# A change to a kernel

A Trainium2 kernel in Tile. Each change is traced through the code before it is run; then its result is given, and at the end why.

## The inputs

From the reference program:

~~~python
D_MODEL = 2048
BATCH = 1
SEQ = 256
DEPTH = 2
MIX_WIDTH = D_MODEL
HY_WIDTH = MIX_WIDTH // 2
HY_ORDER = 2
HY_DIRS = 2
HY_EMB = 33
HY_BANDS = (HY_EMB - 1) // 2
HY_FFN = 64
HY_RATE_MIN = 3.07
HY_RATE_MAX = 15.35
SHORT_CONV = 3
GLA_WIDTH = MIX_WIDTH - HY_WIDTH
GLA_HEADS = 4
GLA_DK = GLA_WIDTH // (2 * GLA_HEADS)
GLA_DV = GLA_WIDTH // GLA_HEADS
GLA_RANK = 16
GLA_TAU = 16.0
GLA_CHUNK = 64
RW_HEAD = 64
RW_HEADS = D_MODEL // RW_HEAD
RW_DECAY_LORA = 96
RW_ICLR_LORA = 96
RW_GATE_LORA = 256
RW_LOG_DECAY_MAX = 0.606531
RW_GN_EPS = 64e-5
D_FF = 4 * D_MODEL
NORM_EPS = 1e-6
N_EVEN = (DEPTH + 1) // 2
N_ODD = DEPTH // 2
PROJ_SPLITS = (3 * HY_WIDTH, GLA_HEADS * GLA_DK, GLA_HEADS * GLA_DK, GLA_WIDTH, GLA_WIDTH, GLA_RANK, GLA_RANK)
IN_WIDTH = sum(PROJ_SPLITS)
kernel_name = 'hybrid_hyena_gla_rwkv7_encoder'
_first_inputs = setup_inputs
~~~

The reference program's inputs, by name, type and shape:

~~~text
x: float32 [1, 256, 2048]
c: float32 [1, 2048]
mix_norm_g: float32 [1, 2048]
mix_ada_w: float32 [1, 2048, 6144]
mix_ada_b: float32 [1, 6144]
ab_w_in: float32 [1, 2048, 6176]
ab_w_out: float32 [1, 2048, 2048]
hy_conv_w: float32 [1, 3, 3072]
hy_conv_b: float32 [1, 3072]
hy_ffn_w1: float32 [1, 33, 64]
hy_ffn_b1: float32 [1, 64]
hy_freq1: float32 [1, 64]
hy_ffn_w2: float32 [1, 64, 64]
hy_ffn_b2: float32 [1, 64]
hy_freq2: float32 [1, 64]
hy_ffn_w3: float32 [1, 64, 4096]
hy_decay: float32 [1, 4096]
hy_skip: float32 [1, 2, 1024]
gla_up: float32 [1, 2, 16, 512]
gla_up_b: float32 [1, 2, 512]
gla_norm_g: float32 [1, 1024]
tm_norm_g: float32 [1, 2048]
tm_ada_w: float32 [1, 2048, 6144]
tm_ada_b: float32 [1, 6144]
rw_mu: float32 [1, 6, 2048]
rw_w_r: float32 [1, 2048, 2048]
rw_w_k: float32 [1, 2048, 2048]
rw_w_v: float32 [1, 2048, 2048]
rw_w0: float32 [1, 2, 2048]
rw_w1: float32 [1, 2, 2048, 96]
rw_w2: float32 [1, 2, 96, 2048]
rw_a0: float32 [1, 2, 2048]
rw_a1: float32 [1, 2, 2048, 96]
rw_a2: float32 [1, 2, 96, 2048]
rw_g1: float32 [1, 2048, 256]
rw_g2: float32 [1, 256, 2048]
rw_k_k: float32 [1, 2048]
rw_k_a: float32 [1, 2048]
rw_r_k: float32 [1, 32, 64]
rw_gn_g: float32 [1, 2048]
rw_gn_b: float32 [1, 2048]
rw_w_o: float32 [1, 2048, 2048]
ffn_norm_g: float32 [2, 2048]
ffn_ada_w: float32 [2, 2048, 6144]
ffn_ada_b: float32 [2, 6144]
ffn_w1: float32 [2, 2048, 8192]
ffn_w2: float32 [2, 8192, 2048]
final_norm_g: float32 [2048]
~~~

## The kernel

This version passes the check below. Parts that the changes do not touch are left out, as marked.

~~~python
import math
from itertools import chain
from contextlib import ExitStack, nullcontext
import numpy as np
import concourse.bass as bass
from concourse import mybir
F32 = mybir.dt.float32
F32R = mybir.dt.float32r
AF = mybir.ActivationFunctionType
ALU = mybir.AluOpType
AX = mybir.AxisListType
PSUM = bass.MemoryType.PSUM
P = 128
T = 256
D = 2048
KT = D // P
NB = 512
KG = 4
FF = 8192
EPS = 1e-6
SUBS = ("mix", "f0", "tm", "f1")
FX, FN, NU, XD = 2, 3, 0, 4
PT = ("0111111", "0111")
RHY, RGL, RWO, RF0, RF1 = 2.4, 2, 0.6, 1.2, 0.8
HA, HB, HN, HT = 1000, 1000, 0, 0
LG, MK, XS, TB, DU, RP, IB, L1, MP, AP = 2, 7, 4, 0, -8.0, 1, 3, 0, 3, 5
W1, W2 = 2, 2
BG, IV, CH, MT, B0, B1, M0, M1, LD = (10, 10, 10, 10, 10, 10, 10, 10, 10, 5, 5, 5, 5, 5, 5, 5, 5, 5), 12, 7, (5, 5, 5, 5, 5, 5, 5, 5, 5, 5, 5, 2, 3, 2, 3, 2, 3, 2), 3, 14, 6, 6, 6
PK = 8
RH, ZZ = (0, 2.4, 2, 2), 0
NF, F1, TF = 2, 2, 0
PR, PQ = 'mppp', 'mppp'
RE, VE = 0, 0
QM = "sp"
FQ, NA = (0, 2), 0
TK, HK, HS, DV = 4, 0, 4, -12.0
def _weight_blocks(w):
    k, n = w.shape
    return w.reshape(k // (KG * P), KG, P, n // NB, NB).transpose(3, 0, 2, 1, 4)
def _cols(v):
    return np.asarray(v).reshape(-1, P).T
class _Pack:
    def __init__(self):
        self.parts, self.at, self.n = [], {}, 0
    def add(self, name, a):
        full = np.zeros((P, a.shape[1]), np.float32)
        full[: a.shape[0]] = a
        self.parts.append(full)
        self.at[name] = (self.n, a.shape[1])
        self.n += a.shape[1]
    def array(self):
        return np.concatenate(self.parts, axis=1)
# ... lines 53 to 66 left out
    tiles = lambda a: np.concatenate(np.split(a, a.shape[0] // P, axis=0), axis=1).astype(np.float32)
# ... lines 68 to 73 left out
def _block_tri(c, strict, rev):
    i = np.arange(P)
    same = (i[:, None] // c) == (i[None, :] // c)
    d = i[None, :] - i[:, None]
    if rev:
        d = -d
    return (same & (d > 0 if strict else d >= 0)).astype(np.float32)
def _gla_constants():
    o = {}
    for d in range(2):
        m = _block_tri(64, False, d == 1)
        o[f"tri{d}"] = m / 16.0
        o[f"gm{d}"] = m
    return o
def _rwkv_constants():
    o = {}
    for d in range(2):
        st = _block_tri(64, True, d == 1)
        inc = _block_tri(64, False, d == 1)
        o[f"cum{d}"] = np.concatenate([st, inc], axis=1) * np.float32(-0.606531)
        st64, inc64 = st[:64, :64], inc[:64, :64]
        z = np.zeros((64, 64), np.float32)
        top = np.concatenate([z, inc64], axis=1)
        bot = np.concatenate([st64, inc64], axis=1)
        o[f"mm{d}"] = np.concatenate([bot, top] if d else [top, bot], axis=0)
    lower = np.tril(np.ones((64, 64), np.float32), -1)
    o["nm"] = np.concatenate([lower, lower], axis=0)
    h = np.arange(P) // 64
    o["bo"] = (h[:, None] == h[None, :]).astype(np.float32)
    return o
def layout(i):
    a = {}
    a["x"] = np.asarray(i["x"])[0]
    rows = lambda w: np.asarray(w).T.reshape(3 * KT, P, 2, D // 2)
    a["ada_mix"] = rows(i["mix_ada_w"][0])
    a["ada_f0"] = rows(i["ffn_ada_w"][0])
# ... lines 110 to 150 left out
    for n in ("rw_gn_g", "rw_gn_b"):
        pk.add(n, _cols(np.asarray(i[n])[0]))
    pk.add("rw_r_k", np.asarray(i["rw_r_k"])[0].reshape(KT, P).T)
    for j in range(6):
        pk.add(f"mu{j}", _cols(np.asarray(i["rw_mu"])[0, j]))
    pk.add("kk", _cols(np.asarray(i["rw_k_k"])[0]))
    pk.add("ka", _cols(np.asarray(i["rw_k_a"])[0]))
    a["pv"] = pk.array()
    rk = _Pack()
    rk1 = _Pack()
    for n, v in _rwkv_constants().items():
        (rk1 if n[:3] in ("cum", "nm") else rk).add(n, v)
    a["rc"], a["rc1"] = rk.array(), rk1.array()
    for n in "rkv":
        a[f"rw_{n}"] = _weight_blocks(np.asarray(i[f"rw_w_{n}"])[0])
    a["rw_o"] = _weight_blocks(np.asarray(i["rw_w_o"])[0])
    l1, l2 = np.asarray(i["rw_w1"])[0], np.asarray(i["rw_a1"])[0]
    lo = np.concatenate([l1[0], l1[1], l2[0], l2[1], np.asarray(i["rw_g1"])[0]], axis=1)
    a["rw_lo"] = lo.reshape(8, 2, P, 640).transpose(0, 2, 1, 3)
    up = []
    for w, b in (("rw_w2", "rw_w0"), ("rw_a2", "rw_a0")):
        w, b = np.asarray(i[w])[0], np.asarray(i[b])[0]
        for d in range(2):
            up.append(np.concatenate([w[d], b[d][None]], axis=0))
    a["rw_up"] = np.stack(up, axis=1).reshape(97, 4, 8, T).transpose(2, 0, 1, 3)
    a["rw_g2"] = np.asarray(i["rw_g2"])[0].reshape(2, P, 4, NB).transpose(2, 1, 0, 3)
    hk = _Pack()
    for n in ("hy_ffn_b1", "hy_freq1", "hy_ffn_b2", "hy_freq2"):
        hk.add(n, np.asarray(i[n])[0][:, None])
    hk.add("hy_w1", np.asarray(i["hy_ffn_w1"])[0])
    hk.add("hy_w2", np.asarray(i["hy_ffn_w2"])[0])
# ... lines 182 to 185 left out
    a["hc"] = hk.array()
    a["fg"] = np.asarray(i["final_norm_g"]).reshape(1, D)
    a = {k: np.ascontiguousarray(v, dtype=v.dtype) for k, v in a.items()}
    return a, {**pk.at, "hc": hk.at, "rc": rk.at, "rc1": rk1.at}
class Build:
    def __init__(self, ctx, tc, A, out, at, stages=None, dbg=None):
        self.ctx, self.tc, self.nc, self.A, self.out, self.at = ctx, tc, tc.nc, A, out, at
        self.stages = stages or SUBS + ("final",)
        self.dbg = dbg or {}
        self.n = 0
        self.label = "io"
    def name(self, s="t"):
        self.n += 1
        return f"{self.label}_{s}_{self.n}"
    def t(self, pool, shape, tag, bufs=None, dt=F32):
        return pool.tile(list(shape), dt, name=self.name(tag), tag=tag, bufs=bufs)
    def pool(self, ctx, name, bufs=1, **kw):
        return ctx.enter_context(self.tc.tile_pool(name=name, bufs=bufs, **kw))
    def dump(self, key, ap):
        if key in self.dbg:
            self.nc.sync.dma_start(self.dbg[key], ap)
    def run(self):
        nc, ctx, A = self.nc, self.ctx, self.A
        self.const = self.pool(ctx, "const")
        self.wp = self.pool(ctx, "wp", bufs=6)
        self.due, self.rate, self.turn, self.hold, self.starting = 0.0, 0.0, 0, None, False
        self.cut = None
        self.small = self.pool(ctx, "small", bufs=2)
        self.tmp = self.pool(ctx, "tmp", bufs=4)
        self.gstack = ctx.enter_context(ExitStack())
        self.open_gate()
        self.wstack = ctx.enter_context(ExitStack())
        self.open_work()
# ... lines 219 to 240 left out
    def open_ps(self, bufs):
        self.ps = self.pool(self.pstack, self.name("ps"), bufs=bufs, space=PSUM)
    def start(self):
        nc, A = self.nc, self.A
        npv = A["pv"].shape[1]
        self.pv = self.t(self.const, [P, npv], "pv")
        self.ones = self.t(self.const, [P, P], "ones")
# ... lines 248 to 257 left out
    def load_x(self):
        self.open_x(self.A["x"].rearrange("(j p) d -> p j d", p=P))
        self.ssq = self.t(self.small, [P, 2, 4], "ssq")
        for j in range(2):
            for b in range(4):
                self.square_sum(j, b)
    def open_gate(self):
        self.gp = self.pool(self.gstack, self.name("gp"), reuse_waits="tile")
    def open_work(self):
        self.hp = self.pool(self.wstack, self.name("hp"), bufs=4, reuse_waits="tile")
        self.ws = self.pool(self.wstack, self.name("ws"), bufs=3, reuse_waits="tile")
    def open_x(self, src, eng=None):
        self.x = self.t(self.pool(self.xstack, self.name("xp"), side="right", reuse_waits="tile"), [P, 2, D], "x")
        (eng or self.q).dma_start(self.x, src)
    def v(self, name):
        o, n = self.at[name]
        return self.pv[:, o : o + n]
# ... lines 275 to 290 left out
    def bg(self, n=1):
        for _ in range(n):
            while len(self.ada_next) < AP:
                u = self.ada_load()
                if u is None:
                    break
                self.ada_next.append(u)
            if not self.ada_next:
                return False
            with self.behind():
                self.ada_half(*self.ada_next.pop(0))
        return True
    def bg_gen(self, n):
        for _ in range(n):
            if self.bg():
                yield 1
    def need(self, s, third, i=KT - 1):
        while self.ada_done.get((s, third), -1) < i:
            assert self.bg()
        return self.ada_out[(s, third)]
    def ada_half(self, s, third, i, w, j):
        nc, V = self.nc, self.nc.vector
# ... lines 313 to 332 left out
    def spread(self, r, n, out):
        nc = self.nc
        dg = self.t(self.tmp, [P, 4, P], "u")
        pt = self.t(self.ps, [P, 4, P], "ps")
        for q in range(4):
            nc.vector.tensor_scalar(dg[:, q], self.ident, r[:, 4 * n + q : 4 * n + q + 1], None, ALU.mult)
            nc.tensor.matmul(pt[:, q], lhsT=self.ones, rhs=dg[:, q], start=True, stop=True)
        nc.scalar.copy(out, pt.rearrange("p q t -> p (q t)"))
    def square_sum(self, j, b):
        junk = self.t(self.tmp, [P, NB], "u")
        self.nc.scalar.activation(junk, self.x[:, j, b * NB : (b + 1) * NB], AF.Square, accum_out=self.ssq[:, j, b : b + 1])
# ... lines 344 to 356 left out
    def row_rstd(self):
        nc = self.nc
        tot = self.t(self.small, [P, 2], "tot")
        nc.vector.tensor_reduce(tot, self.ssq, AX.X, ALU.add)
        return self.rstd(tot, D, EPS, [P, 2])
    def norm_t(self, s, split=True):
        h, step = self.norm_steps(s, split)
        for k2 in range(KT // 2):
            step(k2)
        return (lambda k: [a[:, k % 8, :] for a in h[k // 8]]) if split else h
    def norm_steps(self, s, split=True):
# ... lines 368 to 379 left out
        def step(k2):
# ... lines 381 to 395 left out
            u = self.t(self.tmp, [P, 2, T], "u")
            hi, lo = (a[:, 2 * k2 % 8 : 2 * k2 % 8 + 2, :] for a in h[k2 // 4])
            for q in range(2):
                k = 2 * k2 + q
                nc.scalar.activation(hi[:, q, :], pt[:, q, :], AF.Identity, bias=sh[:, k : k + 1], scale=gs[:, k : k + 1])
                if s == "mix" and NA:
                    nc.scalar.activation(u[:, q, :], pt[:, q, :], AF.Identity, bias=sh[:, k : k + 1], scale=gs[:, k : k + 1])
                else:
                    nc.vector.tensor_scalar(u[:, q, :], pt[:, q, :], gs[:, k : k + 1], sh[:, k : k + 1], ALU.mult, ALU.add)
            nc.gpsimd.tensor_tensor(lo, u, hi, ALU.subtract)
            return u
        return h, step
    def split(self, a, hi, lo, eng=None):
        self.nc.scalar.copy(hi, a)
        d = (eng or self.nc.vector).tensor_tensor(lo, a, hi, ALU.subtract)
        if eng is None:
            self.cut = d.ins
    def behind(self):
        return self.tc.issue_after(self.cut) if self.cut is not None and self.label[0] == "f" else nullcontext()
    def held(self, i):
        if self.hold and self.hold[i]:
            self.hold[i] -= 1
            return self.tc.issue_after(self.hold[0])
        return nullcontext()
    def parts(self, w):
        v = [self.t(self.ws, list(w.shape), t, dt=F32R) for t in ("wh", "wl")]
        with self.held(2):
            self.split(w, *v)
        return v
    def load(self, name, n, i, pools):
        self.turn += 1
        w = self.t(pools[self.turn % len(pools)], [P, 2, NB], "w")
        self.dma = self.nc.sync.dma_start(w, self.A[name][n, i // 2][:, i % 2 * 2 : i % 2 * 2 + 2]).ins
        self.tick(self.rate / 2)
        return w
    def tick(self, n):
        self.due += n
        while self.due >= 1.0:
            self.due -= 1.0
            self.bg()
    def prod(self, out, l, r, start, stop):
        mm = self.nc.tensor.matmul
        mm(out, lhsT=l[0], rhs=r[0], start=start, stop=False)
        mm(out, lhsT=l[0], rhs=r[1], start=False, stop=False)
        mm(out, lhsT=l[1], rhs=r[0], start=False, stop=stop)
    def feat_tiles(self, pt, i, v, act):
        for j in range(2):
            k = 2 * i + j
            for q in range(4):
                c = slice(q * P, (q + 1) * P)
                self.prod(pt[q // 2][:, q % 2, :], [a[:, j, c] for a in v], act(k), k == 0 and q % 2 == 0, k == KT - 1 and q % 2 == 1)
    def feat_block(self, name, n, act, pools):
        pt = [self.t(self.mm, [P, 2, T], "mm") for _ in range(2)]
        for i in range(KT // 2):
            self.feat_tiles(pt, i, self.parts(self.load(name, n, i, pools)), act)
        return pt
    def tok_block(self, name, n, ks, act, pools):
        pt = [self.t(self.mm, [P, NB], "mm") for _ in range(2)]
        for i in range(ks[0] // 2, ks[1] // 2):
            v = self.parts(self.load(name, n, i, pools))
            for m in range(2):
                c = slice(m * P, (m + 1) * P)
                for j in range(2):
                    k = 2 * i + j
                    hi, lo = act(k)
                    self.prod(pt[m], (hi[:, c], lo[:, c]), [a[:, j] for a in v], k == ks[0], k == ks[1] - 1)
        return pt
    def residual(self, s, n, pt, last=True):
        nc = self.nc
        r = self.need(s, 2)
        sl = slice(n * NB, (n + 1) * NB)
        if s == "tm":
            gate = self.gates[n // 2][:, 2 * (n % 2) : 2 * (n % 2) + 2, :].rearrange("p a t -> p (a t)")
        else:
            gate = self.gate[:, sl]
        if n == 0 and last:
            self.ssq = self.t(self.small, [P, 2, 4], "ssq")
        for m in range(2):
            if True:
                u = self.t(self.tmp, [P, NB], "u")
                nc.vector.tensor_tensor(u, pt[m], gate, ALU.mult)
                (nc.gpsimd if m < RP and s == "tm" else nc.vector).tensor_tensor(self.x[:, m, sl], self.x[:, m, sl], u, ALU.add)
                if last:
                    self.square_sum(m, n)
    def hc(self, name):
        o, n = self.at["hc"][name]
        return self.hcv[:, o : o + n]
# ... lines 483 to 500 left out
        nc, A = self.nc, self.A
# ... lines 502 to 557 left out
    def spectral(self, bp, src, k, cb):
        nc = self.nc
        F = self.hc("F")
# ... lines 561 to 582 left out
    def short_conv(self, bp, pt, n, tag="b"):
        nc = self.nc
        u = self.t(bp, [P, 4, T], tag)
        for q in range(4):
            c = n * 4 + q
            w = [self.v(f"cw{j}")[:, c : c + 1] for j in range(3)]
            src = pt[q // 2][:, q % 2, :]
            nc.scalar.activation(u[:, q, :], src, AF.Identity, bias=self.v("cb")[:, c : c + 1], scale=w[1])
            nc.vector.scalar_tensor_tensor(u[:, q, 1:], src[:, : T - 1], w[0], u[:, q, 1:], ALU.mult, ALU.add)
            nc.vector.scalar_tensor_tensor(u[:, q, : T - 1], src[:, 1:], w[2], u[:, q, : T - 1], ALU.mult, ALU.add)
        return u
    def to_time(self, bp, u):
        nc = self.nc
        o = self.t(bp, [P, 2, NB], "b")
        for tt in range(2):
            pt = self.t(self.ps, [P, NB], "ps")
            for q in range(4):
                nc.tensor.transpose(pt[:, q * P : (q + 1) * P], u[:, q, tt * P : (tt + 1) * P], self.ident)
            nc.scalar.copy(o[:, tt, :], pt)
        return o
    def spectrum(self, spec, o):
        while len(spec) <= o:
            next(self.fil, None)
        return spec[o]
    def hblock(self, n, lhs):
        self.rate = RH[(4, 1, 3, 5).index(n)]
        return self.feat_block("w_in", n, lhs, [self.wp])
    def hyena(self, bp, out, spec, lhs, cb, first):
        nc = self.nc
        G = self.hc("G")
# ... lines 613 to 636 left out
    def gla(self, bp, lhs):
        nc, A = self.nc, self.A
        H = 4
# ... lines 640 to 716 left out
        S = {}
# ... lines 718 to 733 left out
        G = [self.t(bp, [P, 1024], "b") for _ in range(2)]
# ... lines 735 to 774 left out
        return out
    def mix(self):
        nc = self.nc
        yq = self.ctx.enter_context(ExitStack())
        yp = self.pool(yq, "yp", bufs=4, reuse_waits="tile")
        with ExitStack() as st:
            self.lp = self.pool(st, "lp")
            bp = self.pool(st, "bp", bufs=13, reuse_waits="tile")
            n = self.A["hc"].shape[1]
            self.hcv = self.t(self.lp, [P, n], "hc")
# ... lines 785 to 792 left out
            h, norm = self.norm_steps("mix")
# ... lines 794 to 845 left out
        yq.close()
    def rc(self, name):
        for pack, t in self.rcv.items():
            if name in self.at[pack]:
                o, n = self.at[pack][name]
                return t[:, o : o + n]
    def pt(self, shape):
        if self.npt is not None:
            self.npt += 1
        return self.t(self.ps, shape, "ps") if self.npt is None or self.pr[self.npt % len(self.pr)] == "p" else self.t(self.mm, shape, "mm")
    def weave(self, *streams):
        live = [[0.0, *g] if len(g) == 3 else [0.0, *g, 0] for g in streams if g[0] is not None]
        while live:
            s = min(live, key=lambda s: (s[0] + 0.5) / s[2])
            s[0] += 1
            if s[3]:
                with self.tc.high_priority(s[3]):
                    done = next(s[1], None) is None
            else:
                done = next(s[1], None) is None
            if done:
                live.remove(s)
    def paced(self):
        lag = self.lag
        return self.tc.issue_after(self.marks[-lag]) if lag and len(self.marks) >= lag else nullcontext()
    def take(self, gen, n):
        for _ in range(n):
            if gen is not None and next(gen, None) is not None:
                yield 1
    def inv_sqrt(self, v, pool, tag, bufs=None):
        nc = self.nc
        r, q = (self.t(pool, list(v.shape), tag, bufs=bufs) for _ in range(2))
        nc.scalar.activation(r, v, AF.Ln)
        nc.scalar.activation(r, r, AF.Exp, scale=-0.5)
        nc.vector.scalar_tensor_tensor(q, r, -0.5, r, ALU.mult, ALU.mult)
        nc.vector.tensor_tensor(q, q, v, ALU.mult)
        return r, q
    def mixed(self, h, xx, j, k, o):
        self.nc.vector.scalar_tensor_tensor(o, xx[k // 8][:, k % 8, :], self.v(f"mu{j}")[:, k : k + 1], h[k // 8][:, k % 8, :], ALU.mult, ALU.add)
    def open_linear(self, st, bufs, fine):
        self.fine, self.xb = fine, bufs + 1
        self.ws = self.pool(st, self.name("ws"), bufs=bufs, reuse_waits="tile")
        self.xt = self.pool(st, self.name("xt"), bufs=bufs, reuse_waits="tile")
    def split_weights(self, w, v):
        m = 2 * NB // self.fine
        flat = lambda a, j: a.rearrange("p k n -> p (k n)")[:, j * m : (j + 1) * m]
        for j in range(self.fine):
            self.split(flat(w, j), *(flat(a, j) for a in v))
    def stream(self, name, n, src, tiles):
        nc = self.nc
        w = [self.load(name, n, 0, [self.wp])]
        def ahead(i):
            x = self.t(self.xt, [P, 2, 2, T], "x", bufs=self.xb, dt=F32R)
            nc.sync.dma_start(x.bitcast(F32), src[:, 2 * i : 2 * i + 2])
            if 2 * i + 2 < tiles:
                w.append(self.load(name, n, i + 1, [self.wp]))
            v = [self.t(self.ws, [P, 2, NB], t, dt=F32R) for t in ("wh", "wl")]
            self.split_weights(w[i], v)
            return x, v
        nxt = ahead(0)
        yield 1
        for i in range(tiles // 2):
            x, v = nxt
            if 2 * i + 2 < tiles:
                nxt = ahead(i + 1)
            for k in range(2):
                yield 2 * i + k, [x[:, k, a] for a in range(2)], [a[:, k, :] for a in v]
    def rwkv_linear(self, name, n, j, out):
        steps = self.stream(name, n, self.xd[j], KT)
        yield next(steps)
        pt = [self.t(self.mm, [P, 2, T], "mm") for _ in range(2)]
        for k, x, w in steps:
            for q in range(4):
                c = slice(q * P, (q + 1) * P)
                with self.paced() if q == 0 else nullcontext():
                    self.prod(pt[q // 2][:, q % 2, :], [a[:, c] for a in w], x, k == 0 and q % 2 == 0, k == KT - 1 and q % 2 == 1)
            yield 1
        out = out()
        for q in range(2):
            self.nc.scalar.copy(out[:, 2 * q : 2 * q + 2, :], pt[q])
        yield 1
    def in_turn(self, gens, lead):
        for i, g in enumerate(gens):
            n = 18 if i == 0 else 17
            for j in range(n):
                if j == n - lead and i + 1 < len(gens):
                    next(gens[i + 1])
                next(g)
                yield 1
            next(g, None)
    def rwkv_out(self, yd, ns, k0, k1, pts, pool):
        nc = self.nc
        self.npt = None
# ... lines 939 to 947 left out
        w, x = [], {}
        def load(u):
            i, n = units[u]
            w.append(self.load("rw_o", n, i, [self.wp]))
        def ahead(u):
            i, n = units[u]
            if i not in x:
                x.clear()
                x[i] = [self.t(self.xt, [P, 2, T], t, dt=F32R) for t in ("xh", "xl")]
                y = self.t(self.xt, [P, 2, T], "xu", bufs=2)
                nc.sync.dma_start(y, yd[:, 2 * i : 2 * i + 2, :])
                self.split(y, *x[i], nc.gpsimd)
            if u + 1 < len(units):
                load(u + 1)
            v = [self.t(self.ws, [P, 2, NB], t, dt=F32R) for t in ("wh", "wl")]
            self.split_weights(w[u], v)
            return x[i], v
        def ready(u):
            return u == len(units) or self.tails >= min(2 * units[u][0] + 2, 14)
# ... lines 967 to 970 left out
        for u, (i, n) in enumerate(units):
# ... lines 972 to 976 left out
            for k in range(2):
                for m in range(2):
                    with self.paced() if m == 0 else nullcontext():
                        self.prod(pts[n][m], [a[:, k, m * P : (m + 1) * P] for a in y], [a[:, k, :] for a in v], i + k == 0, 2 * i + k == PK - 1 and k1 == PK)
                yield 1
    def rwkv(self):
        nc, A, tc = self.nc, self.A, self.tc
        self.wstack.close()
        self.gstack.close()
        xs = tc.dram_tile([P, 2, D], F32, name="x_spill")
        self.xd = {j: tc.dram_tile([P, KT, 2, T], F32, name=f"mix{j}") for j in (0, 2, 3)}
        yd = tc.dram_tile([P, KT, T], F32, name="y_spill")
        self.ab = [tc.dram_tile([P, 2304 + 8], F32, name=f"ab{p}") for p in range(16)]
        self.nd = [tc.dram_tile([P, 2, 1024], F32, name=f"nd{b}") for b in range(4)]
        self.rx = [tc.dram_tile([4, 32, 1024], F32, name=f"rx{b}") for b in range(4)]
        self.rt = [tc.dram_tile([4, 32, 1024], F32, name=f"rt{b}") for b in range(4)]
        self.npt, self.marks, self.tails, self.lag = 0, [], 0, L1
        self.pr = PR
        with ExitStack() as st:
            kp = self.pool(st, "kp", reuse_waits="tile")
            self.hg = self.t(kp, [P, 2, T], "hg")
            self.ksc = self.t(kp, [P, 2, KT], "ksc")
            nc.vector.tensor_scalar(self.ksc[:, 0, :], self.v("ka"), 0.5, None, ALU.mult)
            nc.vector.tensor_scalar(self.ksc[:, 1, :], self.v("ka"), -0.5, 1.0, ALU.mult, ALU.add)
            vp = self.pool(st, "vp", reuse_waits="tile")
            vt = {}
            def values(n, pool):
                def tiles():
                    vt[n] = self.t(pool, [P, 4, T], "v")
                    return vt[n]
                yield from self.rwkv_linear("rw_v", n, 3, tiles)
            st1 = st.enter_context(ExitStack())
            self.open_linear(st1, 3, W1)
            rk = self.pool(st1, "rk", reuse_waits="tile")
            self.rcv = {}
            for n, pool in (("rc", kp), ("rc1", rk)):
                self.rcv[n] = self.t(pool, [P, A[n].shape[1]], n)
                nc.scalar.dma_start(self.rcv[n], A[n])
            self.hw = self.t(rk, [97, 2, T], "hw")
            self.ha = self.t(rk, [97, 2, T], "ha")
            kr = {}
            def keys(n):
                k, r = (self.t(rk, [P, 4, T], t, bufs=2) for t in ("k", "r"))
                kr[n] = [r, k]
                yield from self.rwkv_linear("rw_k", n, 2, lambda: k)
                kr[n] += self.norm_keys(rk, n, k)
            mains = [g for n in range(4) for g in (keys(n), self.rwkv_linear("rw_r", n, 0, lambda n=n: kr[n][0]))]
            mains = self.in_turn(mains + [values(0, vp)], LD)
            with ExitStack() as st2:
                self.hp = self.pool(st2, "hp", bufs=4, reuse_waits="tile")
                h, norm = self.norm_steps("tm", False)
                xx = [self.t(self.hp, [P, 8, T], "h") for _ in range(2)]
                for k2 in range(8):
                    norm(k2)
                    a, o = (z[k2 // 4][:, 2 * k2 % 8 : 2 * k2 % 8 + 2] for z in (h, xx))
                    (nc.vector if k2 < XD else nc.gpsimd).tensor_tensor(o[:, :, 1 : T - 1], a[:, :, : T - 2], a[:, :, 2:], ALU.add)
                    nc.gpsimd.tensor_copy(o[:, :, 0], a[:, :, 1])
                    nc.gpsimd.tensor_copy(o[:, :, T - 1], a[:, :, T - 2])
                    nc.vector.scalar_tensor_tensor(o, o, 0.5, a, ALU.mult, ALU.subtract)
                nc.scalar.dma_start(xs, self.x)
                self.xstack.close()
                self.rate = 0.0
                mixes = self.spill_mixes(h, xx)
                for _ in range(8):
                    next(mixes)
                self.weave((self.lora(h, xx), 16), (mixes, 16), (self.take(mains, 35), 35))
            se = st.enter_context(ExitStack())
            self.ep = self.pool(se, "ep", side="right", reuse_waits="tile")
            with st1:
                p1 = self.pool(st1, "p1", reuse_waits="tile")
                for n in range(4):
                    r, k, kk, kh = kr[n]
                    up = [None, None]
                    def lane(o):
                        for i in range(2):
                            p = 4 * n + 2 * i + o
                            if o == 0:
                                up[i] = self.t(p1, [97, 4, T], "up", bufs=2)
                                nc.sync.dma_start(up[i], A["rw_up"][p // 2])
                            c = p % 4
                            yield from self.rwkv_keys(p1, p, r[:, c, :], k[:, c, :], kk[:, c, :], kh[:, c, :], up[i][:, :, o * P : (o + 1) * P])
                    def late():
                        for _ in range(3):
                            yield 1
                        yield from lane(1)
                    self.weave((self.take(mains, 34), 34 if n < 3 else 17), (lane(0), 21), (late(), 24), (self.invert(n - 1) if 0 < n <= IB else None, 34))
            with ExitStack() as st1:
                self.open_linear(st1, 2, W2)
                p2 = self.pool(st1, "p2", reuse_waits="tile")
                tc.keep_in_program_order(nc.scalar.preload_act_table_set("natural_log_exp_and_others"))
                self.marks, self.lag = [], LG
                self.pr = PQ
                inv = chain.from_iterable(self.invert(b) for b in range(IB, 4))
                self.rz = [self.t(p2, [P, 2, 2, T], f"r{i}") for i in range(2)]
# ... lines 1071 to 1073 left out
                Z = [self.pair_load(p2, p) for p in range(2)]
                pts = {}
                self.part = tc.dram_tile([4, P, NB], F32, name="part")
                def work():
# ... lines 1078 to 1089 left out
                def spread_gate(pool):
                    r, g = self.need("tm", 2), self.t(pool, [P, 4, T], "v")
                    for i in range(2):
                        self.spread(r, 2 * len(self.gates) + i, g[:, 2 * i : 2 * i + 2, :].rearrange("p a t -> p (a t)"))
                    self.gates.append(g)
# ... lines 1095 to 1130 left out
                for n in range(4):
                    if n == TB:
                        for _ in self.rwkv_out(yd, (3,), PK, 14, pts, self.ps):
                            pass
                    w = self.load("rw_o", n, KT // 2 - 1, [self.wp])
                    v = [self.t(self.ws, [P, 2, NB], t, dt=F32R) for t in ("wh", "wl")]
                    self.split_weights(w, v)
                    for k in range(2):
                        for m in range(2):
                            self.prod(pts[n][m], [a[:, k, m * P : (m + 1) * P] for a in y], [a[:, k, :] for a in v], False, k == 1)
                    self.residual("tm", n, pts[n])
        self.open_gate()
        self.open_work()
    def spill_mixes(self, h, xx):
        for j in (2, 0, 3):
            for k in range(0, KT, 2):
                u = self.t(self.tmp, [P, 2, T], "u")
                for q in range(2):
                    self.mixed(h, xx, j, k + q, u[:, q, :])
                x = self.t(self.xt, [P, 2, 2, T], "xs", bufs=2, dt=F32R)
                self.split(u, x[:, :, 0], x[:, :, 1], self.nc.gpsimd)
                self.nc.sync.dma_start(self.xd[j][:, k : k + 2], x.bitcast(F32))
                yield 1
    def lora(self, h, xx):
        nc, A = self.nc, self.A
        acc = [self.t(self.ps, [P, 2, T], "ps") for _ in range(3)]
        for k in range(KT):
            w = self.t(self.wp, [P, 640], "w")
            nc.sync.dma_start(w, A["rw_lo"][k // 2][:, k % 2])
            for n, j in enumerate((1, 4, 5)):
                m = 96 if n < 2 else P
                z = self.t(self.tmp, [P, T], "u")
                self.mixed(h, xx, j, k, z)
                for d in range(2):
                    c0 = n * 192 + d * m
                    nc.tensor.matmul(acc[n][:m, d, :], lhsT=w[:, c0 : c0 + m], rhs=z, start=k == 0 and d == 0, stop=k == KT - 1 and d == 1)
            yield 1
        hw, ha, hg = self.hw, self.ha, self.hg
        nc.vector.memset(hw[96:97], 1.0)
        nc.vector.memset(ha[96:97], 1.0)
        nc.scalar.activation(hw[:96], acc[0][:96], AF.Tanh)
        nc.scalar.copy(ha[:96], acc[1][:96])
        nc.scalar.activation(hg, acc[2], AF.Tanh, scale=0.5)
        nc.gpsimd.tensor_scalar(hg, hg, 0.5, 0.5, ALU.mult, ALU.add)
    def norm_keys(self, rp, n, k):
        nc = self.nc
        V = nc.vector
# ... lines 1178 to 1192 left out
    def rwkv_keys(self, rp, p, r, k, kk, kh, up):
        nc, A = self.nc, self.A
        V, Gp, S, PE = nc.vector, nc.gpsimd, nc.scalar, nc.tensor
        top, bot = slice(0, 64), slice(64, 128)
        c4 = lambda ap: ap.rearrange("p (c t) -> p c t", t=64)
# ... lines 1198 to 1200 left out
        bon = self.t(rp, [P, T + 8], "bon", bufs=2)
        Gp.tensor_tensor(kr, k, r, ALU.mult)
        S.activation(kr, kr, AF.Copy, scale=self.v("rw_r_k")[:, p : p + 1])
        for d in range(2):
            sig = self.t(rp, [P, 2, P], "sig", bufs=3)
            pt = self.pt([P, 2, P])
            for tt in range(2):
                PE.matmul(pt[:, tt, :], lhsT=self.hw[:, d, tt * P : (tt + 1) * P], rhs=up[:, d, :], start=True, stop=True)
            S.activation(sig, pt, AF.Tanh, scale=0.5)
            Gp.tensor_scalar(sig, sig, 0.5, 0.5, ALU.mult, ALU.add)
            th = self.t(rp, [P, T], "th", bufs=3)
            pt = self.pt([P, T])
            PE.matmul(pt, lhsT=up[:, 2 + d, :], rhs=self.ha[:, d, :], start=True, stop=True)
            S.activation(th, pt, AF.Tanh, scale=0.5)
            sc = self.t(rp, [P, T], "sc", bufs=4)
            S.activation(sc, th, AF.Identity, scale=self.ksc[:, 0, p : p + 1], bias=self.ksc[:, 1, p : p + 1])
            scs.append(sc)
            yield 1
            u = [self.t(rp, [P, T], f"u{n}", bufs=3) for n in range(2)]
            V.scalar_tensor_tensor(u[d], th, 1.0, kh, ALU.add, ALU.mult)
            Gp.tensor_tensor(u[1 - d], sc, k, ALU.mult)
            ab = self.t(rp, [P, 1024], "ab", bufs=4)
            ar = ab[:, :512].rearrange("p (a t) -> p a t", a=2)
            bk = ab[:, 512:].rearrange("p (c n t) -> p c n t", c=4, n=2)
            en = self.t(rp, [P, T], "en", bufs=3)
            pt = self.pt([P, 2, 2, P])
            for tt in range(2):
                mark = PE.matmul(pt[:, tt].rearrange("p a t -> p (a t)"), lhsT=sig[:, tt, :], rhs=self.rc(f"cum{d}"), start=True, stop=True)
            S.activation(ar.rearrange("p a (t i) -> p t a i", t=2), pt, AF.Exp)
            S.activation(en.rearrange("p (t i) -> p t i", t=2), pt[:, :, 1, :], AF.Exp, scale=-1.0)
            if d == 0:
                Gp.tensor_copy(bon[:, T : T + 4], c4(ar[:, 1, :])[:, :, 63])
            else:
                for c in range(4):
                    Gp.tensor_copy(bon[:, T + 7 - c : T + 8 - c], ar[:, 1, 64 * c : 64 * c + 1])
            if MP & 1:
                self.marks.append(mark.ins)
            yield 1
            V.tensor_tensor(ar[:, 0, :], ar[:, 0, :], kk, ALU.mult)
            for n in range(2):
                V.tensor_tensor(bk[:, :, n, :], c4(u[n]), c4(en), ALU.mult)
            V.tensor_tensor(ar[:, 1, :], ar[:, 1, :], r, ALU.mult)
            yield 1
            nt = self.t(rp, [P, 2, 2, 64], "N", bufs=4)
            pts = []
            for hd, hs in enumerate((top, bot)):
                pt = self.pt([P, 2, 64])
                for c in range(4):
                    x, y = ar[hs, 0, c * 64 : c * 64 + 64], bk[hs, c, d, :]
                    if d:
                        x, y = y, x
                    mark = PE.matmul(pt[64 * (c % 2) : 64 * (c % 2) + 64, c // 2, :], lhsT=x, rhs=y, start=True, stop=True)
                pts.append(pt)
            if MP & 2:
                self.marks.append(mark.ins)
            yield 1
            for hd in range(2):
                V.tensor_tensor(nt[:, hd], pts[hd], self.rc("nm").unsqueeze(1).to_broadcast([P, 2, 64]), ALU.mult)
            nc.sync.dma_start(self.nd[b][:, d, 256 * pb : 256 * pb + 256], nt.rearrange("p h t j -> p (h t j)"))
            nc.sync.dma_start(self.ab[p][:, 1024 * d : 1024 * d + 1024], ab)
            yield 1
        Gp.tensor_tensor(scs[0], scs[0], scs[1], ALU.add)
        Gp.tensor_tensor(kr, kr, scs[0], ALU.mult)
        pt = self.pt([P, T])
        PE.matmul(pt, lhsT=self.rc("bo"), rhs=kr, start=True, stop=True)
        S.copy(bon[:, :T], pt)
        nc.sync.dma_start(self.ab[p][:, 2048:], bon)
        yield 1
    def invert(self, b):
        nc, V = self.nc, self.nc.vector
        nd = self.nd[b]
        e = self.t(self.ep, [P, 32, 32], "E")
        for d in range(2):
            for quad in range(4):
                src = bass.AP(tensor=nd.tensor, offset=nd.offset + 32 * quad * 2048 + 1024 * d + 32 * (quad % 2), ap=[[64, 16], [2048, 32], [1, 32]])
                nc.sync.dma_start(e[64 * d + 16 * quad : 64 * d + 16 * quad + 16], src)
        t = self.t(self.ep, [P, 32, 32], "T")
        nc.gpsimd.memset(t, 0.0)
        nc.gpsimd.memset(t.rearrange("p i j -> p (i j)")[:, ::33], 1.0)
        yield 1
        for k in range(31):
            n, m = 31 - k, k + 1
            z = self.t(self.ep, [P, 256], "z", bufs=2)[:, : n * m].rearrange("p (i j) -> p i j", i=n)
            V.tensor_tensor(z, e[:, k + 1 :, k : k + 1].to_broadcast([P, n, m]), t[:, k : k + 1, :m].to_broadcast([P, n, m]), ALU.mult)
            V.tensor_tensor(t[:, k + 1 :, :m], t[:, k + 1 :, :m], z, ALU.subtract)
            yield 1
        tr = self.t(self.ep, [P, 32, 32], "E")
        nc.scalar.copy(tr, t.rearrange("p i j -> p j i"))
        for d in range(2):
            ps = slice(64 * d, 64 * d + 64)
            for dst, src in ((self.rt[b], t if d == 0 else tr), (self.rx[b], tr if d == 0 else t)):
                dst = bass.AP(tensor=dst.tensor, offset=dst.offset + 4096 * d, ap=[[8192, 16], [1024, 4], [1, 1024]])
                nc.sync.dma_start(dst, src[ps].rearrange("p i j -> p (i j)"))
        yield 1
# ... lines 1295 to 1321 left out
        V, Gp, S, PE = nc.vector, nc.gpsimd, nc.scalar, nc.tensor
        halves = (slice(0, 64), slice(64, 128))
        c4 = lambda ap: ap.rearrange("p (c t) -> p c t", t=64)
# ... lines 1325 to 1363 left out
        lo, hi = (slice(0, 32), slice(64, 96)), (slice(32, 64), slice(96, 128))
        pt = self.pt([P, 2, 4, 32])
# ... lines 1366 to 1375 left out
        pt = self.pt([P, 4, 32])
# ... lines 1377 to 1389 left out
        V, Gp, S, PE = nc.vector, nc.gpsimd, nc.scalar, nc.tensor
# ... lines 1391 to 1397 left out
        at = lambda d, c: 4 + (c + 1) % 4 if d else c
# ... lines 1399 to 1447 left out
        pt = self.pt([P, T])
# ... lines 1449 to 1465 left out
        V, Gp, S, PE = nc.vector, nc.gpsimd, nc.scalar, nc.tensor
        p, o, bon = z["p"], z["o"], z["bon"]
        col = lambda n: self.v(n)[:, p : p + 1]
        pt = self.pt([P, T])
        PE.matmul(pt, lhsT=self.rc("bo"), rhs=o, start=True, stop=True)
# ... lines 1471 to 1476 left out
        pt = self.pt([P, T])
        PE.matmul(pt, lhsT=self.rc("bo"), rhs=sq, start=True, stop=True)
# ... lines 1479 to 1485 left out
        S.activation(o, o, AF.Identity, scale=col("rw_gn_g"), bias=col("rw_gn_b"))
        yield 1
        Gp.tensor_tensor(o, o, bon, ALU.add)
        pt = self.pt([P, T])
# ... lines 1490 to 1496 left out
    def ffn(self, s):
        nc = self.nc
        l = int(s[1])
        with ExitStack() as st:
            hid_p = self.pool(st, "hid", bufs=8, reuse_waits="tile")
            wx = self.pool(st, "wx", bufs=7, reuse_waits="tile")
            pools = [(self.wp, wx)[int(i)] for i in PT[l]]
            self.due = DU if l else DV
# ... lines 1505 to 1521 left out
    def final(self):
# ... lines 1523 to 1532 left out
        V = nc.vector
# ... lines 1534 to 1548 left out
def kernel(**inputs):
    import concourse.bacc as bacc
    import concourse.tile as tile
    from concourse.bass_utils import run_bass_kernel_spmd
    arrays, at = layout(inputs)
    nc = bacc.Bacc("TRN2", target_bir_lowering=False, num_devices=1, dynamic_dma_scratch_size=1024)
    A = {n: nc.dram_tensor(f"in_{n}", a.shape, mybir.dt.from_np(a.dtype), kind="ExternalInput").ap() for n, a in arrays.items()}
    out = nc.dram_tensor("out", (T, D), F32, kind="ExternalOutput").ap()
    with tile.TileContext(nc, schedule_with_timeline_sim=True) as tc, ExitStack() as ctx:
        Build(ctx, tc, A, out, at).run()
    r = run_bass_kernel_spmd(nc, [{f"in_{n}": a for n, a in arrays.items()}], core_ids=[0])
    return r.results[0]["out"].reshape(1, T, D)
~~~

## The check

Each version is built for the chip and then run in the instruction-level simulator with its race detector on. The run must end, and the outputs must be finite and agree with the reference within bounds. A version can fail by a data race, a semaphore race, a deadlock, NaN or inf, wrong values, a read of memory that it has not written, or a refusal by the build. The simulator fills memory that was never written with NaN and refuses most reads of bytes that still belong to an earlier tile. Tile gives a tile its slot at its first write; tiles of one tag take their slots in the order in which the code first writes them, while other ready work may be reordered; a deadlock over slots is found when the kernel is built.

## Change 1, to the kernel above

~~~diff
--- before.py
+++ after.py
@@ -24,9 +24,9 @@
 RHY, RGL, RWO, RF0, RF1 = 2.4, 2, 0.6, 1.2, 0.8
 HA, HB, HN, HT = 1000, 1000, 0, 0
 LG, MK, XS, TB, DU, RP, IB, L1, MP, AP = 2, 7, 4, 0, -8.0, 1, 3, 0, 3, 5
-W1, W2 = 2, 2
+W1, W2 = 1, 1
 BG, IV, CH, MT, B0, B1, M0, M1, LD = (10, 10, 10, 10, 10, 10, 10, 10, 10, 5, 5, 5, 5, 5, 5, 5, 5, 5), 12, 7, (5, 5, 5, 5, 5, 5, 5, 5, 5, 5, 5, 2, 3, 2, 3, 2, 3, 2), 3, 14, 6, 6, 6
-PK = 8
+PK, PF = 8, 3
 RH, ZZ = (0, 2.4, 2, 2), 0
 NF, F1, TF = 2, 2, 0
 PR, PQ = 'mppp', 'mppp'
@@ -96,8 +96,6 @@
         top = np.concatenate([z, inc64], axis=1)
         bot = np.concatenate([st64, inc64], axis=1)
         o[f"mm{d}"] = np.concatenate([bot, top] if d else [top, bot], axis=0)
-    lower = np.tril(np.ones((64, 64), np.float32), -1)
-    o["nm"] = np.concatenate([lower, lower], axis=0)
     h = np.arange(P) // 64
     o["bo"] = (h[:, None] == h[None, :]).astype(np.float32)
     return o
@@ -159,7 +157,7 @@
     rk = _Pack()
     rk1 = _Pack()
     for n, v in _rwkv_constants().items():
-        (rk1 if n[:3] in ("cum", "nm") else rk).add(n, v)
+        (rk1 if n[:3] == "cum" else rk).add(n, v)
     a["rc"], a["rc1"] = rk.array(), rk1.array()
     for n in "rkv":
         a[f"rw_{n}"] = _weight_blocks(np.asarray(i[f"rw_w_{n}"])[0])
@@ -172,7 +170,8 @@
         w, b = np.asarray(i[w])[0], np.asarray(i[b])[0]
         for d in range(2):
             up.append(np.concatenate([w[d], b[d][None]], axis=0))
-    a["rw_up"] = np.stack(up, axis=1).reshape(97, 4, 8, T).transpose(2, 0, 1, 3)
+    up = np.stack(up, axis=1).reshape(97, 4, 8, T).transpose(2, 0, 1, 3)
+    a["rw_up"] = np.concatenate([up, np.zeros((8, 15, 4, T), np.float32)], axis=1)
     a["rw_g2"] = np.asarray(i["rw_g2"])[0].reshape(2, P, 4, NB).transpose(2, 1, 0, 3)
     hk = _Pack()
     for n in ("hy_ffn_b1", "hy_freq1", "hy_ffn_b2", "hy_freq2"):
@@ -209,7 +208,7 @@
         self.const = self.pool(ctx, "const")
         self.wp = self.pool(ctx, "wp", bufs=6)
         self.due, self.rate, self.turn, self.hold, self.starting = 0.0, 0.0, 0, None, False
-        self.cut = None
+        self.cut, self.casts, self.wq = None, [], None
         self.small = self.pool(ctx, "small", bufs=2)
         self.tmp = self.pool(ctx, "tmp", bufs=4)
         self.gstack = ctx.enter_context(ExitStack())
@@ -406,10 +405,11 @@
             return u
         return h, step
     def split(self, a, hi, lo, eng=None):
-        self.nc.scalar.copy(hi, a)
+        c = self.nc.scalar.copy(hi, a)
         d = (eng or self.nc.vector).tensor_tensor(lo, a, hi, ALU.subtract)
         if eng is None:
             self.cut = d.ins
+            self.casts = [c.ins]
     def behind(self):
         return self.tc.issue_after(self.cut) if self.cut is not None and self.label[0] == "f" else nullcontext()
     def held(self, i):
@@ -425,7 +425,12 @@
     def load(self, name, n, i, pools):
         self.turn += 1
         w = self.t(pools[self.turn % len(pools)], [P, 2, NB], "w")
-        self.dma = self.nc.sync.dma_start(w, self.A[name][n, i // 2][:, i % 2 * 2 : i % 2 * 2 + 2]).ins
+        src = self.A[name][n, i // 2][:, i % 2 * 2 : i % 2 * 2 + 2]
+        if self.wq is None:
+            self.dma = self.nc.sync.dma_start(w, src).ins
+        else:
+            with self.tc.issue_after(self.casts[-1]):
+                self.wq.dma_start(w, src)
         self.tick(self.rate / 2)
         return w
     def tick(self, n):
@@ -882,8 +887,8 @@
         return r, q
     def mixed(self, h, xx, j, k, o):
         self.nc.vector.scalar_tensor_tensor(o, xx[k // 8][:, k % 8, :], self.v(f"mu{j}")[:, k : k + 1], h[k // 8][:, k % 8, :], ALU.mult, ALU.add)
-    def open_linear(self, st, bufs, fine):
-        self.fine, self.xb = fine, bufs + 1
+    def open_linear(self, st, bufs, fine, xb):
+        self.fine, self.xb = fine, xb
         self.ws = self.pool(st, self.name("ws"), bufs=bufs, reuse_waits="tile")
         self.xt = self.pool(st, self.name("xt"), bufs=bufs, reuse_waits="tile")
     def split_weights(self, w, v):
@@ -893,12 +898,15 @@
             self.split(flat(w, j), *(flat(a, j) for a in v))
     def stream(self, name, n, src, tiles):
         nc = self.nc
-        w = [self.load(name, n, 0, [self.wp])]
+        w = [self.load(name, n, i, [self.wp]) for i in range(PF)]
         def ahead(i):
-            x = self.t(self.xt, [P, 2, 2, T], "x", bufs=self.xb, dt=F32R)
-            nc.sync.dma_start(x.bitcast(F32), src[:, 2 * i : 2 * i + 2])
-            if 2 * i + 2 < tiles:
-                w.append(self.load(name, n, i + 1, [self.wp]))
+            if isinstance(src, list):
+                x = src[i // 4][:, 2 * i % 8 : 2 * i % 8 + 2]
+            else:
+                x = self.t(self.xt, [P, 2, 2, T], "x", bufs=self.xb, dt=F32R)
+                nc.sync.dma_start(x.bitcast(F32), src[:, 2 * i : 2 * i + 2])
+            if 2 * (i + PF) < tiles:
+                w.append(self.load(name, n, i + PF, [self.wp]))
             v = [self.t(self.ws, [P, 2, NB], t, dt=F32R) for t in ("wh", "wl")]
             self.split_weights(w[i], v)
             return x, v
@@ -984,7 +992,7 @@
         self.wstack.close()
         self.gstack.close()
         xs = tc.dram_tile([P, 2, D], F32, name="x_spill")
-        self.xd = {j: tc.dram_tile([P, KT, 2, T], F32, name=f"mix{j}") for j in (0, 2, 3)}
+        self.xd = {j: tc.dram_tile([P, KT, 2, T], F32, name=f"mix{j}") for j in (0, 3)}
         yd = tc.dram_tile([P, KT, T], F32, name="y_spill")
         self.ab = [tc.dram_tile([P, 2304 + 8], F32, name=f"ab{p}") for p in range(16)]
         self.nd = [tc.dram_tile([P, 2, 1024], F32, name=f"nd{b}") for b in range(4)]
@@ -1006,7 +1014,9 @@
                     return vt[n]
                 yield from self.rwkv_linear("rw_v", n, 3, tiles)
             st1 = st.enter_context(ExitStack())
-            self.open_linear(st1, 3, W1)
+            self.open_linear(st1, 3, W1, 3)
+            xk = self.pool(st1, "xk", reuse_waits="tile")
+            self.xd[2] = [self.t(xk, [P, 8, 2, T], f"xk{i}", dt=F32R) for i in range(2)]
             rk = self.pool(st1, "rk", reuse_waits="tile")
             self.rcv = {}
             for n, pool in (("rc", kp), ("rc1", rk)):
@@ -1035,7 +1045,7 @@
                     nc.vector.scalar_tensor_tensor(o, o, 0.5, a, ALU.mult, ALU.subtract)
                 nc.scalar.dma_start(xs, self.x)
                 self.xstack.close()
-                self.rate = 0.0
+                self.rate, self.wq = 0.0, nc.scalar
                 mixes = self.spill_mixes(h, xx)
                 for _ in range(8):
                     next(mixes)
@@ -1051,17 +1061,17 @@
                         for i in range(2):
                             p = 4 * n + 2 * i + o
                             if o == 0:
-                                up[i] = self.t(p1, [97, 4, T], "up", bufs=2)
+                                up[i] = self.t(p1, [112, 4, T], "up", bufs=2)
                                 nc.sync.dma_start(up[i], A["rw_up"][p // 2])
                             c = p % 4
-                            yield from self.rwkv_keys(p1, p, r[:, c, :], k[:, c, :], kk[:, c, :], kh[:, c, :], up[i][:, :, o * P : (o + 1) * P])
+                            yield from self.rwkv_keys(p1, p, r[:, c, :], k[:, c, :], kk[:, c, :], kh[:, c, :], up[i][:97, :, o * P : (o + 1) * P])
                     def late():
                         for _ in range(3):
                             yield 1
                         yield from lane(1)
                     self.weave((self.take(mains, 34), 34 if n < 3 else 17), (lane(0), 21), (late(), 24), (self.invert(n - 1) if 0 < n <= IB else None, 34))
             with ExitStack() as st1:
-                self.open_linear(st1, 2, W2)
+                self.open_linear(st1, 2, W2, 3)
                 p2 = self.pool(st1, "p2", reuse_waits="tile")
                 tc.keep_in_program_order(nc.scalar.preload_act_table_set("natural_log_exp_and_others"))
                 self.marks, self.lag = [], LG
@@ -1139,6 +1149,7 @@
                         for m in range(2):
                             self.prod(pts[n][m], [a[:, k, m * P : (m + 1) * P] for a in y], [a[:, k, :] for a in v], False, k == 1)
                     self.residual("tm", n, pts[n])
+        self.wq = None
         self.open_gate()
         self.open_work()
     def spill_mixes(self, h, xx):
@@ -1147,9 +1158,13 @@
                 u = self.t(self.tmp, [P, 2, T], "u")
                 for q in range(2):
                     self.mixed(h, xx, j, k + q, u[:, q, :])
-                x = self.t(self.xt, [P, 2, 2, T], "xs", bufs=2, dt=F32R)
+                if j == 2:
+                    x = self.xd[2][k // 8][:, k % 8 : k % 8 + 2]
+                else:
+                    x = self.t(self.hp, [P, 2, 2, T], "xs", bufs=2, dt=F32R)
                 self.split(u, x[:, :, 0], x[:, :, 1], self.nc.gpsimd)
-                self.nc.sync.dma_start(self.xd[j][:, k : k + 2], x.bitcast(F32))
+                if j != 2:
+                    self.nc.sync.dma_start(self.xd[j][:, k : k + 2], x.bitcast(F32))
                 yield 1
     def lora(self, h, xx):
         nc, A = self.nc, self.A
@@ -1208,7 +1223,7 @@
                 PE.matmul(pt[:, tt, :], lhsT=self.hw[:, d, tt * P : (tt + 1) * P], rhs=up[:, d, :], start=True, stop=True)
             S.activation(sig, pt, AF.Tanh, scale=0.5)
             Gp.tensor_scalar(sig, sig, 0.5, 0.5, ALU.mult, ALU.add)
-            th = self.t(rp, [P, T], "th", bufs=3)
+            th = self.t(rp, [P, T], "th", bufs=2)
             pt = self.pt([P, T])
             PE.matmul(pt, lhsT=up[:, 2 + d, :], rhs=self.ha[:, d, :], start=True, stop=True)
             S.activation(th, pt, AF.Tanh, scale=0.5)
@@ -1216,13 +1231,13 @@
             S.activation(sc, th, AF.Identity, scale=self.ksc[:, 0, p : p + 1], bias=self.ksc[:, 1, p : p + 1])
             scs.append(sc)
             yield 1
-            u = [self.t(rp, [P, T], f"u{n}", bufs=3) for n in range(2)]
-            V.scalar_tensor_tensor(u[d], th, 1.0, kh, ALU.add, ALU.mult)
-            Gp.tensor_tensor(u[1 - d], sc, k, ALU.mult)
+            u = self.t(rp, [P, 2, T], "u2", bufs=3)
+            V.scalar_tensor_tensor(u[:, d], th, 1.0, kh, ALU.add, ALU.mult)
+            Gp.tensor_tensor(u[:, 1 - d], sc, k, ALU.mult)
             ab = self.t(rp, [P, 1024], "ab", bufs=4)
             ar = ab[:, :512].rearrange("p (a t) -> p a t", a=2)
             bk = ab[:, 512:].rearrange("p (c n t) -> p c n t", c=4, n=2)
-            en = self.t(rp, [P, T], "en", bufs=3)
+            en = self.t(rp, [P, T], "en", bufs=2)
             pt = self.pt([P, 2, 2, P])
             for tt in range(2):
                 mark = PE.matmul(pt[:, tt].rearrange("p a t -> p (a t)"), lhsT=sig[:, tt, :], rhs=self.rc(f"cum{d}"), start=True, stop=True)
@@ -1237,25 +1252,21 @@
                 self.marks.append(mark.ins)
             yield 1
             V.tensor_tensor(ar[:, 0, :], ar[:, 0, :], kk, ALU.mult)
-            for n in range(2):
-                V.tensor_tensor(bk[:, :, n, :], c4(u[n]), c4(en), ALU.mult)
+            V.tensor_tensor(bk, u.rearrange("p n (c t) -> p c n t", t=64), c4(en).unsqueeze(2).to_broadcast([P, 4, 2, 64]), ALU.mult)
             V.tensor_tensor(ar[:, 1, :], ar[:, 1, :], r, ALU.mult)
             yield 1
             nt = self.t(rp, [P, 2, 2, 64], "N", bufs=4)
-            pts = []
+            pt = self.pt([P, 2, 2, 64])
             for hd, hs in enumerate((top, bot)):
-                pt = self.pt([P, 2, 64])
                 for c in range(4):
                     x, y = ar[hs, 0, c * 64 : c * 64 + 64], bk[hs, c, d, :]
                     if d:
                         x, y = y, x
-                    mark = PE.matmul(pt[64 * (c % 2) : 64 * (c % 2) + 64, c // 2, :], lhsT=x, rhs=y, start=True, stop=True)
-                pts.append(pt)
+                    mark = PE.matmul(pt[64 * (c % 2) : 64 * (c % 2) + 64, hd, c // 2, :], lhsT=x, rhs=y, start=True, stop=True)
             if MP & 2:
                 self.marks.append(mark.ins)
             yield 1
-            for hd in range(2):
-                V.tensor_tensor(nt[:, hd], pts[hd], self.rc("nm").unsqueeze(1).to_broadcast([P, 2, 64]), ALU.mult)
+            S.copy(nt, pt)
             nc.sync.dma_start(self.nd[b][:, d, 256 * pb : 256 * pb + 256], nt.rearrange("p h t j -> p (h t j)"))
             nc.sync.dma_start(self.ab[p][:, 1024 * d : 1024 * d + 1024], ab)
             yield 1
~~~

### Trace

1. Hunks in order.
- `W1, W2 = 1, 1`: `split_weights` makes one split of 1024 elements per weight tile. `PF = 3` is new.
- Constant `nm` removed from `_rwkv_constants` and from the `rc1` test.
- `rw_up` padded with zeros from 97 to 112 rows.
- `self.casts`, `self.wq` added; `split` records its scalar copy.
- `load` issues on `self.wq` under `issue_after(self.casts[-1])` when `wq` is set; tag "w", pool `wp`, 6 slots.
- `open_linear` takes `xb`; tag "x" goes 4 to 3 slots in phase one and stays 3 in phase two.
- `stream` prefetches 3 weight tiles and can read `x` from a list of SBUF tiles.
- `xd[2]` becomes tiles `xk0`, `xk1`, [P, 8, 2, T] F32R.
- `wq = nc.scalar` before the mixes; reset to None at the end of `rwkv`.
- "up" tile is [112, 4, T], sliced `[:97]`.
- `spill_mixes` writes j == 2 into `xk`; "xs" moves to pool `hp`.
- `rwkv_keys`: "th" and "en" 3 to 2 slots, `u` merged into "u2", one `bk` product, one PSUM tile [P, 2, 2, 64] for both heads, `S.copy(nt, pt)` without the mask.

2. `nm` and the mask. The old test `n[:3] in ("cum", "nm")` put `nm` in `rc1`; its only printed reader is the removed product. `nt` now carries diagonal and upper entries too. `invert` loads blocks at column `32 * (quad % 2)` from rows `32 * quad`, the diagonal 32×32 blocks, and reads only `e[:, k + 1 :, k : k + 1]`: k = 0 rows 1..31, k = 15 rows 16..31, k = 30 row 31. All are strictly lower, where the mask was 1. Any other reader of `nd` would be in pair_load or pair_prep, which are left out. The printed reader sees the same values.

3. `rw_up`. After the transpose the shape is (8, 97, 4, 256); 15 zero rows on axis 1 give (8, 112, 4, 256). The DMA fills the whole [112, 4, T] tile, and the matmuls read `up[i][:97]` against `hw` and `ha` of 97 partitions. Bytes per partition stay 4096.

4. `xk`. The writer takes `self.xd[2][k // 8][:, k % 8 : k % 8 + 2]`: k = 0 tile 0 rows 0:2, k = 8 tile 1 rows 0:2, k = 14 tile 1 rows 6:8. The reader takes `src[i // 4][:, 2 * i % 8 : ...]`: i = 0 tile 0 rows 0:2, i = 4 tile 1 rows 0:2, i = 7 tile 1 rows 6:8. The order `(2, 0, 3)` and the eight `next(mixes)` calls trace all eight j == 2 writes before `mains` starts. Writers are the scalar copy and the GpSimd subtract into SBUF F32R, the operand kinds `split` gave "xs". Pool `xk` lives on `st1`, beyond the last `keys(n)`.

5. Weight prefetch indices. With tiles = 16, loads 0..2 come first; `ahead(0)` loads 3, `ahead(4)` loads 7 since 14 < 16, `ahead(5)` loads none since 16 < 16 is false. Eight tiles, and `w[i]` exists before `split_weights(w[i], v)`. `m = 2 * NB // 1 = 1024` covers the [2, 512] tile.

6. Slots of tag "w". A stream holds at most 4 unsplit tiles. `in_turn` with LD = 6 starts the next stream at j = 11 or 12, near k = 10, when the old stream has traced the split of tile 5 or 6 and holds at most 2 more. The new stream asks for 4: at most 6 for the two streams, plus one `lora` tile in the first weave. The old stream's remaining splits wait on "wh"/"wl" slots (3) that its own matmuls free. A cycle over these slots is conceivable; each printed load waits for tiles whose split was traced earlier or whose slot is already held. No cycle is shown. `casts[-1]` exists provided a split with `eng is None` ran earlier, which `parts` does in the layer 0 linears.

7. Space. `xk` adds 2 × 8 × 2 × 256 × 4 = 32768 bytes per partition. "x" gives back 4096, "th" and "en" 1024 each, `nm` 256; "xs" (8192) leaves `xt` for `hp`, which closes with `st2`. "u2" is 3 × 2048, equal to the old 2 × 3 × 1024. Net growth is about 26 KiB during `st2` and 18 KiB after. The total cannot be formed from the printed lines, so a refusal for space stays possible and unproven.

8. "th" and "en" with 2 slots and two lanes. `th` is read in its own step and in the next; `en` is written in one step and read by the `bk` product in the next. Each lane holds one at a time, so 2 slots serve.

9. The `bk` product. `u` [P, n, (c t)] is viewed as [P, c, n, t] = [P, 4, 2, 64], matching `bk`; `en` is broadcast over n. Element (c, n, t) is `u[n][64c + t] * en[64c + t]`, as before. Both halves of `u` are written first, `u[:, d]` by VectorE and `u[:, 1 - d]` by GpSimd, and both inputs start at partition 0.

10. The merged PSUM tile. It holds 2 × 2 × 64 × 4 = 1024 bytes per partition, inside one 2 KiB bank. For hd = 0 the operands sit on partitions 0..63, so the row tile starts at 0; for hd = 1 they sit on 64..127, row tile 64. Outputs: hd 0, c = 0 partitions 0..63 columns 0..63; c = 1 partitions 64..127; c = 3 partitions 64..127 columns 64..127; hd 1, c = 0 partitions 0..63 columns 128..191; c = 3 partitions 64..127 columns 192..255. Every matmul has `start=True, stop=True` and owns its columns, so clearing written-bits harms nothing, and `S.copy` reads only written bytes.

11. Do the two row tiles meet in one bank × quadrant? Before, `pt = self.pt([P, 2, 64])` stood inside the hd loop, giving each row tile its own tile and bank. Now hd 0 and hd 1 both write quadrants 0..1 and 2..3 of one bank. The Trainium skill, TensorE: Matmul & The Clock Gate, states that matmuls start and end in program order but that those in different row groups run concurrently, a few nanoseconds apart. The Trainium skill, PSUM — Partial Sum Buffer, states that different row tiles may not access one bank at the same time, that software must synchronise them, and that such writes raise the collision error at 4 or more fp32 columns; these write 64. The eight matmuls are traced back to back on TensorE with no wait between hd 0, c = 3 and hd 1, c = 0, and Tile gives two TensorE instructions queue order only. Nothing printed separates them.

12. Weighing. The bank conflict of step 11 is present in every call of `rwkv_keys`, first at p = 0, d = 0, and it precedes any use of `nd`. Space (step 7) and slots (step 6) would stop the build earlier, but neither is shown. Missing-mask errors in unseen readers would come later. The expected first failure is the PSUM bank conflict between row tiles 0 and 64.

Verdict before the run: it fails with a data race (chance of passing: 17 in 100).

### Result

The version failed with a data race.

~~~text
PsumBankConflict: PSUM bank conflict (core 0): PE WRITE(tm_mm_2214_13034) and the earlier PE WRITE(tm_mm_2214_13034) both use PSUM bank 1, partitions 0-31, and nothing orders them: the earlier instruction is PE instruction #7748 and engine PE is only synchronized with PE instructions through #7733. PSUM collision: two Tensor Engine matmuls from different row tiles (stationary operands at SBUF partitions 0 and 64, tiling mode 64x64) write the same PSUM bank quadrant (partitions 0-63 and 0-63) without ordering. The PE array runs different row tiles of one tiling mode concurrently; on trn2 this is NRT error 1004 (PSUM_COLLISION) at 4 or more fp32 columns per matmul and silently wrong sums at 1-2 columns.
Prior Instruction I-13037 :  PE Matmult out=[dt.float32@tm_mm_2214_13034_set+64:[[256, 64], [1, 64]]] in=[dt.float32@tm_ab_2197_12946_set+768:[[1024, 64], [1, 64]], dt.float32@tm_ab_2197_12946_set+128:[[1024, 64], [1, 64]]] start_tensor_calc=True stop_tensor_calc=True tile_size=(64, 64) tile_position=(0, 0) 
Current Instruction I-13039 :  PE Matmult out=[dt.float32@tm_mm_2214_13034_set+128:[[256, 64], [1, 64]]] in=[dt.float32@tm_ab_2197_12946_set+66048:[[1024, 64], [1, 64]], dt.float32@tm_ab_2197_12946_set+65536:[[1024, 64], [1, 64]]] start_tensor_calc=True stop_tensor_calc=True tile_size=(64, 64) tile_position=(64, 0) 
~~~

## Trying a fix

Step 11 found it. The conflicting writes I-13037 and I-13039 are the `hd` 0 and `hd` 1 matmuls, row tiles 0 and 64, into bank 1, output offsets +64 and +128 of `tm_mm_2214_13034`. Each head needs its own PSUM tile again.

~~~diff
--- before.py
+++ after.py
@@ -1257,15 +1257,18 @@
             yield 1
             nt = self.t(rp, [P, 2, 2, 64], "N", bufs=4)
-            pt = self.pt([P, 2, 2, 64])
+            pts = []
             for hd, hs in enumerate((top, bot)):
+                pt = self.pt([P, 2, 64])
                 for c in range(4):
                     x, y = ar[hs, 0, c * 64 : c * 64 + 64], bk[hs, c, d, :]
                     if d:
                         x, y = y, x
-                    mark = PE.matmul(pt[64 * (c % 2) : 64 * (c % 2) + 64, hd, c // 2, :], lhsT=x, rhs=y, start=True, stop=True)
+                    mark = PE.matmul(pt[64 * (c % 2) : 64 * (c % 2) + 64, c // 2, :], lhsT=x, rhs=y, start=True, stop=True)
+                pts.append(pt)
             if MP & 2:
                 self.marks.append(mark.ins)
             yield 1
-            S.copy(nt, pt)
+            for hd in range(2):
+                S.copy(nt[:, hd], pts[hd])
             nc.sync.dma_start(self.nd[b][:, d, 256 * pb : 256 * pb + 256], nt.rearrange("p h t j -> p (h t j)"))
             nc.sync.dma_start(self.ab[p][:, 1024 * d : 1024 * d + 1024], ab)
~~~

Two live PSUM tiles never share a bank, so the two row tiles no longer meet. The passing version held the same two tiles per direction, and the unmasked ScalarE copies remain, now one per head. The build already accepted the SBUF total. The remaining risks are a slot cycle and a left-out reader of `nd` that needs the mask. Chance of passing: 83 in 100.

The patched version passed the check.

The run confirms that separate tiles close the conflict and that the outputs stay within bounds without the mask; the patched version was not run on a chip. The patch cures the fault: the heads again write different banks, with no wait added. It gives up the shared PSUM tile and the single evacuation, now two ScalarE copies. The feared slot cycle did not appear, and no left-out reader of `nd` put the outputs out of bounds. The other hunks were not tested singly.

## Why change 1 failed

The rule comes from the Trainium skill, PSUM — Partial Sum Buffer: matmuls from different row tiles of one tiling mode may not write one bank × quadrant at once, even in disjoint columns. On a chip these 64-column writes would raise error 1004 whenever they overlap (not run). Before the change, `pt = self.pt([P, 2, 64])` inside the `hd` loop gave each row tile its own bank.

The trace in hindsight. Step 11 decided it, by the right cause. The boundary it cites, hd 0, c = 3, writes partitions 64..127; the reported partner of hd 1, c = 0 is hd 0, c = 2.

Step 7 is false in "about 26 KiB during `st2`": "th" and "en" live in `p1`, opened after `st2` closes, so growth is 32768 − 4096 − 256 = 28416 bytes.

The first run reached `rwkv_keys`, so the build had found space and no slot cycle (steps 6, 7). The patched version also drops the mask and passes, which settles step 2 in the simulator. Steps 2 and 6 leaned partly on left-out lines. The message confirms d = 0 but does not name p.

To carry over. When a change merges PSUM tiles, list for each matmul the start partition of its operands and the partitions it writes. Matmuls from different row tiles of one tiling mode whose writes share any quadrant of one bank need separate tiles, a wait or an explicit drain, even when their columns are disjoint.
